# A change to a kernel

A Trainium2 kernel in Tile. Each change is traced through the code before it is run; then its result is given, and at the end why.

## The inputs

From the reference program:

~~~python
D_MODEL = 1024
BATCH = 1
SEQ = 512
DEPTH = 1
DEC_BATCH = 8
DEC_SEQ = 8
PAST_LEN = 2048
PAGE_SIZE = 128
BRANCH_W = D_MODEL // 2
N_BRANCH = 3
RET_HEADS = 4
RET_DV = BRANCH_W // RET_HEADS
RET_DK = RET_DV // 2
RET_W = RET_HEADS * RET_DV
RET_CHUNK = 128
ATT_HEADS = 8
ATT_KV_HEADS = 2
ATT_DH = BRANCH_W // ATT_HEADS
WINDOW = 128
CONV_DIM = BRANCH_W
CONV_W = 3
D_FF = 4 * D_MODEL
D_PLE = 256
EPS = 1e-6
IN_SPLITS = (RET_HEADS * RET_DK, RET_HEADS * RET_DK, RET_W, RET_W,
             ATT_HEADS * ATT_DH, ATT_KV_HEADS * ATT_DH, ATT_KV_HEADS * ATT_DH,
             CONV_DIM, CONV_DIM, CONV_DIM, N_BRANCH * D_MODEL)
N_IN = sum(IN_SPLITS)
kernel_name = 'hybrid_retention_swa_shortconv_decoder_step'
_drawn_inputs = setup_inputs
def setup_inputs(seed: int = 0) -> dict:
    key = jax.random.key(seed)
    ks = jax.random.split(key, 24)
    f32 = jnp.float32
    win = min(WINDOW, PAST_LEN)
    def nrm(k, shape, scale):
        return jax.random.normal(k, shape, f32) * scale
    def gain(k):
        return 1.0 + 0.05 * jax.random.normal(k, (DEPTH, D_MODEL), f32)
    return {
        'x_prompt': nrm(ks[0], (BATCH, SEQ, D_MODEL), 1.0),
        'x_sample': nrm(ks[1], (DEC_BATCH, DEC_SEQ, D_MODEL), 1.0),
        'p_prompt': nrm(ks[2], (DEPTH, BATCH, SEQ, D_PLE), 1.0),
        'p_sample': nrm(ks[3], (DEPTH, DEC_BATCH, DEC_SEQ, D_PLE), 1.0),
        'state_ret': nrm(ks[4], (DEPTH, DEC_BATCH, RET_HEADS, RET_DK, RET_DV), 1.0),
        'cache_win_k': nrm(ks[5], (DEPTH, DEC_BATCH, win, ATT_KV_HEADS, ATT_DH), 1.0),
        'cache_win_v': nrm(ks[6], (DEPTH, DEC_BATCH, win, ATT_KV_HEADS, ATT_DH), 1.0),
        'state_conv': nrm(ks[7], (DEPTH, DEC_BATCH, CONV_W - 1, CONV_DIM), 1.0),
        'g_mix_pre': gain(ks[8]),
        'w_in': nrm(ks[9], (DEPTH, D_MODEL, N_IN), D_MODEL ** -0.5),
        'conv_w': nrm(ks[10], (DEPTH, CONV_W, CONV_DIM), CONV_W ** -0.5),
        'attn_sinks': nrm(ks[11], (DEPTH, ATT_HEADS), 0.5),
        'w_branch': nrm(ks[12], (DEPTH, N_BRANCH, BRANCH_W, D_MODEL), BRANCH_W ** -0.5),
        'w_out': nrm(ks[13], (DEPTH, D_MODEL, D_MODEL), D_MODEL ** -0.5),
        'g_mix_post': gain(ks[14]),
        'g_ffn_pre': gain(ks[15]),
        'w_ff1': nrm(ks[16], (DEPTH, D_MODEL, D_FF), D_MODEL ** -0.5),
        'w_ff2': nrm(ks[17], (DEPTH, D_FF, D_MODEL), D_FF ** -0.5),
        'g_ffn_post': gain(ks[18]),
        'g_ple': gain(ks[19]),
        'w_ple_gate': nrm(ks[20], (DEPTH, D_MODEL, D_MODEL), D_MODEL ** -0.5),
        'w_ple_proj': nrm(ks[21], (DEPTH, D_PLE, D_MODEL), D_PLE ** -0.5),
    }
def setup_inputs(seed=0):
    import zlib
    import numpy as np
    out = dict(_drawn_inputs(seed))
    spreads = {}
    factors = {'attn_sinks': 4.232, 'g_ple': 23.482}
    for name, (base, spread) in spreads.items():
        noise = np.random.default_rng([zlib.crc32(name.encode()), seed]).standard_normal(out[name].shape)
        drawn = base * np.exp(spread * noise) if base else spread * noise
        out[name] = __import__('jax').numpy.asarray(drawn.astype(out[name].dtype))
    for name, factor in factors.items():
        out[name] = (out[name] * factor).astype(out[name].dtype)
    return out
~~~

## The kernel

This version passes the check below. Parts that the changes do not touch are left out, as marked.

~~~python
from contextlib import ExitStack
import concourse.bass as bass
import concourse.tile as tile
from concourse import mybir
from concourse._compat import with_exitstack
F32 = mybir.dt.float32
F32R = mybir.dt.float32r
AF = mybir.ActivationFunctionType
ALU = mybir.AluOpType
AX = mybir.AxisListType
P = 128
SKEW = 4
WARM = 10
T = 576
H = 288
NP = 512
EPS = 1e-6
SLOPES = [2.0 ** (-(h + 1)) for h in range(8)]
C_IDENT, C_DMASK, C_QDEC, C_KDEC, C_CDEC, C_DMS, C_QDS, C_KDS, C_DIST, C_ATTS, C_END = (
    0, 128, 640, 1152, 1156, 1158, 1414, 1446, 1478, 1734, 2118)
S_G, S_CW, S_SC, S_SINK, S_SINKS, S_END = 0, 40, 52, 116, 124, 125
def panels():
    out = []
    def cols(name, ms):
        for m in ms:
            out.append([(name, k, m) for k in range(8)])
# ... lines 27 to 56 left out
def decoder_step(ctx: ExitStack, tc: tile.TileContext, xT, pT, W, consts, smalls, s0q, s0t, ckT, cv,
                 yT, o_rp, o_rs, o_akT, o_avT, o_ck, o_cv, o_conv):
    nc = tc.nc
    V, A, G, PE = nc.vector, nc.scalar, nc.gpsimd, nc.tensor
    cpool = ctx.enter_context(tc.tile_pool(name="cpool", bufs=1))
    big = ctx.enter_context(tc.tile_pool(name="big", bufs=15))
    wst = ctx.enter_context(tc.tile_pool(name="wst", bufs=2))
    spill = ctx.enter_context(tc.tile_pool(name="spill", bufs=1, space=bass.MemoryType.DRAM))
    whi = ctx.enter_context(tc.tile_pool(name="whi", bufs=3))
    wlo = ctx.enter_context(tc.tile_pool(name="wlo", bufs=3))
    tmp = ctx.enter_context(tc.tile_pool(name="tmp", bufs=5))
    hlf = ctx.enter_context(tc.tile_pool(name="hlf", bufs=3))
    sml = ctx.enter_context(tc.tile_pool(name="sml", bufs=3))
    mixer = ctx.enter_context(ExitStack())
    mpool = mixer.enter_context(tc.tile_pool(name="mpool", bufs=1))
    bgt = mixer.enter_context(tc.tile_pool(name="bgt", bufs=5))
    psum = ctx.enter_context(tc.tile_pool(name="psum", bufs=8, space=bass.MemoryType.PSUM))
    uid = [0]
    def nm(s):
        uid[0] += 1
        return f"{s}{uid[0]}"
    def bigt(dt=F32, s="big"):
        return big.tile([P, 4, T], dt, tag="big", name=nm(s))
    def tmpt(dt=F32):
        return tmp.tile([P, T], dt, tag="tmp", name=nm("tmp"))
    def bgtile(dt=F32):
        return bgt.tile([P, 512], dt, tag="bgt", name=nm("bgt"))
    def bank(s="ps"):
        return psum.tile([P, 512], F32, tag="ps", name=nm(s))
    def halft():
        return hlf.tile([P, H], F32, tag="hlf", name=nm("hlf"))
    class Act8:
        def __init__(self, dt=F32, s="a8", n=2):
            self.t = [bigt(dt, s) for _ in range(n)]
        def __call__(self, k):
            return self.t[k // 4][:, k % 4, :]
# ... lines 93 to 96 left out
    def prep(j, pieces=1, pool=None):
        if j >= len(plan) or j in wprep:
            return
        if pool is None:
            st = wst.tile([P, 8, P], F32, tag="wst", name=nm("wst"))
        else:
            st = pool.tile([P, 8, P], F32, tag="big", name=nm("wst"))
        ph, pl = wpools[nprep[0] % len(wpools)]
        nprep[0] += 1
        hi = ph.tile([P, 8, P], F32R, tag="whi", name=nm("whi"))
        lo = pl.tile([P, 8, P], F32R, tag="wlo", name=nm("wlo"))
# ... lines 108 to 116 left out
    def wtile():
        ph, pl = wpools[nprep[0] % len(wpools)]
        nprep[0] += 1
        return (ph.tile([P, 8, P], F32R, tag="whi", name=nm("whi")), pl.tile([P, 8, P], F32R, tag="wlo", name=nm("wlo")))
    rawpools = [wst]
    nraw = [0]
    def rawtile():
        pool = rawpools[nraw[0] % len(rawpools)]
        nraw[0] += 1
        return pool.tile([P, 8, P], F32, tag="wst", name=nm("wst"))
    def whalves(raw, n=8):
        hi, lo = wtile()
        A.copy(out=hi[:, :n, :], in_=raw[:, :n, :])
        V.tensor_tensor(out=lo[:, :n, :], in0=raw[:, :n, :], in1=hi[:, :n, :].bitcast(F32), op=ALU.subtract)
        return hi, lo
    def load(dst, src):
        nc.sync.dma_start(out=dst.rearrange("p k m -> p (k m)"), in_=src)
    class Pair:
        def __init__(self, j):
            self.w = {}
            self.gen = self.prep(j)
        def prep(self, j):
            Q = 4 * P
# ... lines 140 to 161 left out
    def prep_pairs(js):
        for j in js:
            q = Pair(j)
            groups.append(q)
            yield from q.gen
    def product(bank, w, x, start):
        (hi, lo), s = w
        for j in range(4):
            xh, xl = x(j)
            for i, (lhs, rhs) in enumerate(((hi, xh), (hi, xl), (lo, xh))):
                PE.matmul(bank[:, :H], lhsT=lhs[:, s + j, :], rhs=rhs, start=start and j == 0 and i == 0,
                          stop=j == 3 and i == 2, skip_group_check=True)
    class Operands:
        def __init__(self, xh, xl):
            self.xh, self.xl = xh, xl
            self.s = []
        def make(self, src, j):
# ... lines 179 to 181 left out
            t = stmp.tile([P, 4, H], F32, tag="stmp", name=nm("stmp"))
# ... lines 183 to 191 left out
        def __call__(self, name):
            if name in ("a11", "a12", "a22"):
                k0, h = 4 * (name[2] == "2"), HS[name[1] == "2"]
                return lambda j: (self.xh(k0 + j)[:, h], self.xl(k0 + j)[:, h])
            i = ("s1", "s2", "s3", "x3").index(name)
            return lambda j: (self.s[j][0][:, i, :], self.s[j][1][:, i, :])
# ... lines 198 to 234 left out
    def need(j):
        for _ in prep(j):
            pass
    def nextw(ahead=2):
        j = pos[0]
        for q in range(j, j + ahead + 1):
            need(q)
        pos[0] += 1
        return wprep.pop(j)
    bg = []
    def pump(n=1):
        for _ in range(n):
            while bg:
                try:
                    next(bg[0])
                    break
                except StopIteration:
                    bg.pop(0)
    def drain():
        while bg:
            pump()
    HS = (slice(0, H), slice(H, T))
    def mm(w, kw, ps, xh, xl, first, last):
        hi, lo = w
        for lhs, rhs, s, e in ((hi, xh, first, False), (hi, xl, False, False), (lo, xh, False, last)):
            for i, p in enumerate(ps):
                if p is not None:
                    PE.matmul(p[:, :H], lhsT=lhs[:, kw, :], rhs=rhs[:, HS[i]], start=s, stop=e)
    def unit(w, xh, xl, kws, ks, half=None):
        ps = [bank("pm") if half in (None, i) else None for i in range(2)]
        n = len(ks)
        for q in range(n):
            mm(w, kws[q], ps, xh(ks[q]), xl(ks[q]), q == 0, q == n - 1)
            if q % 4 == 3:
                pump()
        return ps
    def kgroup(ws, xh, xl, half=None):
        ps = [[bank("pm") if half in (None, i) else None for i in range(2)] for _ in ws]
        for k in range(8):
            for w, p in zip(ws, ps):
                mm(w, k, p, xh(k), xl(k), k == 0, k == 7)
        return ps
    ones_d = cpool.tile([P, P], F32, name="ones_d")
    V.memset(ones_d, 1.0 / 1024.0)
    ones_h = mpool.tile([P, P], F32, name="ones_h")
    V.memset(ones_h, 1.0 / 128.0)
    mhalf = cpool.tile([P, 18], F32, name="mhalf")
    V.memset(mhalf, -0.5)
    A.activation(mhalf[:, 17:], mhalf[:, 17:], AF.Copy)
    warm = bank("warm")
    for _ in range(WARM):
        PE.matmul(warm[:, :P], lhsT=ones_d, rhs=ones_d, start=True, stop=True)
    sm = cpool.tile([P, S_END], F32, name="sm")
    A.dma_start(out=sm, in_=smalls)
    X = Act8(F32, "x")
    cst = mpool.tile([P, C_END], F32, name="cst")
    ident = cst[:, C_IDENT:C_IDENT + P]
    def gain(i, k):
        return sm[:, S_G + 8 * i + k:S_G + 8 * i + k + 1]
    def rsqrt(v, w, out, c=1.0):
        nb = w // 32
# ... lines 296 to 298 left out
        a = sml.tile([P, 18], F32, tag="rs_a", name=nm("rs_a"))
        b = sml.tile([P, 18], F32, tag="rs_b", name=nm("rs_b"))
        d = sml.tile([P, 18], F32, tag="rs_d", name=nm("rs_d"))
        a, b, d = a[:, :nb], b[:, :nb], d[:, :nb]
        V.tensor_scalar(a, tv[:, :, 0], EPS, None, op0=ALU.add)
        G.tensor_tensor(out=b, in0=a, in1=mhalf[:, :nb], op=ALU.pow)
        V.scalar_tensor_tensor(d, b, -0.5 * c, b, op0=ALU.mult, op1=ALU.mult)
        V.tensor_tensor(out=d, in0=d, in1=a, op=ALU.mult)
        t2 = tmpt()
        t2v = t2[:, :w].rearrange("p (b q) -> p b q", q=32)
        V.scalar_tensor_tensor(t2v, d.unsqueeze(2).to_broadcast([P, nb, 32]), 1.5 * c,
                               b.unsqueeze(2).to_broadcast([P, nb, 32]), op0=ALU.add, op1=ALU.mult)
        V.transpose(out, t2[:, :w])
    def stats(sq_sum, rb, i):
        p = bank("pb")
        PE.matmul(p[:, :H], lhsT=ones_d, rhs=sq_sum[:, HS[i]], start=True, stop=True)
        rsqrt(p[:, :H], H, rb[:, HS[i]])
    def sqsum(src, k, acc):
        if k == 0:
            A.activation(acc, src, AF.Square)
        else:
            s = tmpt()
            A.activation(s, src, AF.Square)
            V.tensor_tensor(out=acc, in0=acc, in1=s, op=ALU.add)
    def split_gain(src, gi, k, hi, lo):
        A.activation(hi, src, AF.Copy, scale=gain(gi, k))
        V.scalar_tensor_tensor(lo, src, gain(gi, k), hi.bitcast(F32), op0=ALU.mult, op1=ALU.subtract)
    def split(src, hi, lo):
        A.copy(out=hi, in_=src)
        V.tensor_tensor(out=lo, in0=src, in1=hi.bitcast(F32), op=ALU.subtract)
    def times_r(out, ps, r):
        for i in range(2):
            V.tensor_tensor(out=out[:, HS[i]], in0=ps[i][:, :H], in1=r[:, HS[i]], op=ALU.mult)
    ident_k = list(range(8))
    XH, XL = Act8(F32R, "xh"), Act8(F32R, "xl")
    ss = cpool.tile([P, T], F32, tag="ss", name="ss1")
    rb = cpool.tile([P, T], F32, tag="rb", name="rb1")
    with tc.high_priority():
# ... lines 337 to 346 left out
        for _ in prep(2, 1, big):
            pass
    ps_first = kgroup([wprep.pop(0), wprep.pop(1)], XH, XL)
    pos[0] = 2
    for k in range(8):
        sqsum(X(k), k, ss)
    def later(fs):
        for f, a in fs:
            yield
            f(*a)
    raw = []
    for ps in ps_first:
        z = tmpt()
        for i in range(2):
            A.copy(out=z[:, HS[i]], in_=ps[i][:, :H])
        raw.append(z)
    bg.append(later([(stats, (ss, rb, 0)), (stats, (ss, rb, 1))]))
    pump()
    ps_first = [unit(nextw(), XH, XL, ident_k, ident_k)]
    drain()
    nc.sync.dma_start(out=cst, in_=consts)
    def z_unit():
        if ps_first:
            return ps_first.pop(0)
        return unit(nextw(), XH, XL, ident_k, ident_k)
    rq = bigt(F32, "rq")
    rk = bigt(F32, "rk")
    rv = bigt(F32, "rv")
    rg = bigt(F32, "rg")
    G.memset(rq, 0.0)
    for t in range(2):
        for hh in range(2):
            r = slice(64 * hh, 64 * hh + 64)
            V.tensor_tensor(out=rq[r, 2 * t + hh, :], in0=raw[t][r, :], in1=rb[r, :], op=ALU.mult)
    for t in range(2):
        times_r(rk[:, t, :], z_unit(), rb)
    for t in range(4):
        times_r(rv[:, t, :], z_unit(), rb)
    for t in range(4):
        z = tmpt()
        times_r(z, z_unit(), rb)
        th = tmpt()
        A.activation(th, z, AF.Tanh, scale=0.5)
        V.scalar_tensor_tensor(rg[:, t, :], th, 1.0, z, op0=ALU.add, op1=ALU.mult)
    RH, RL = bigt(F32R, "rh"), bigt(F32R, "rl")
    def ret_out(po, w, c0):
        ov = po[:, :4 * w]
        sq = bgtile()
        A.activation(sq[:, :4 * w], ov, AF.Square)
        yield
        yield
        pn = bank("pb")
        PE.matmul(pn[:, :4 * w], lhsT=ones_h, rhs=sq[:, :4 * w], start=True, stop=True)
        rs = bgtile()
        rsqrt(pn[:, :4 * w], 4 * w, rs[:, :4 * w], 0.5)
        t1 = bgtile()
        t1v = t1[:, :4 * w].rearrange("p (h i) -> p h i", h=4)
        V.tensor_tensor(out=t1v, in0=ov.rearrange("p (h i) -> p h i", h=4), in1=rg[:, :, c0:c0 + w], op=ALU.mult)
        V.tensor_tensor(out=t1[:, :4 * w], in0=t1[:, :4 * w], in1=rs[:, :4 * w], op=ALU.mult)
        split(t1v, RH[:, :, c0:c0 + w], RL[:, :, c0:c0 + w])
    def hrow(h):
        return slice(64 * (h % 2), 64 * (h % 2) + 64)
    def ret_gen():
        vt = big.tile([P, 4, T], F32, tag="big", name="vt")
        state = None
        for c in range(4):
            cs = slice(128 * c, 128 * c + 128)
            pv = bank("pb")
            for h in range(4):
                PE.transpose(pv[:, 128 * h:128 * h + 128], rv[:, h, cs], ident)
            vc = vt[:, c, :512]
            A.copy(out=vc, in_=pv)
            pst = bank("pb")
            for h in range(4):
                PE.matmul(pst[:, 128 * h:128 * h + 128], lhsT=rk[:, h // 2, cs], rhs=rq[:, h, cs],
                          start=True, stop=True)
            st = bgtile()
            V.tensor_tensor(out=st, in0=pst, in1=cst[:, C_DMASK:C_DMASK + 512], op=ALU.mult)
            pk = bank("pb")
            for hp in range(2):
                PE.transpose(pk[:, 128 * hp:128 * hp + 128], rk[:, hp, cs], ident)
            kd = bgtile()
            V.tensor_tensor(out=kd[:, :256].rearrange("p (h d) -> p h d", h=4),
                            in0=pk[:, :256].rearrange("p (h d) -> p h d", h=4),
                            in1=cst[:, C_KDEC:C_KDEC + 4].unsqueeze(2).to_broadcast([P, 4, 64]), op=ALU.mult)
            if c:
                qd = bgtile().rearrange("p (h i) -> p h i", h=4)
                V.tensor_tensor(out=qd, in0=rq[:, :, cs],
                                in1=cst[:, C_QDEC:C_QDEC + 512].rearrange("p (h i) -> p h i", h=4), op=ALU.mult)
            yield
            yield
            po = bank("pb")
            for h in range(4):
                o = po[:, 128 * h:128 * h + 128]
                PE.matmul(o, lhsT=vc[:, 128 * h:128 * h + 128], rhs=st[:, 128 * h:128 * h + 128], start=True, stop=c == 0)
                if c:
                    PE.matmul(o, lhsT=state[:, h // 2, :], rhs=qd[:, h, :], start=False, stop=True)
            yield
            yield
            pu = bank("pb")
            for h in range(4):
                PE.matmul(pu[hrow(h), 128 * (h // 2):128 * (h // 2) + 128], lhsT=kd[:, 64 * h:64 * h + 64],
                          rhs=vc[:, 128 * h:128 * h + 128], start=True, stop=True)
            new = mpool.tile([P, 2, P], F32, tag="rstate", name=nm("rstate"), bufs=2)
            if c == 0:
                A.copy(out=new, in_=pu[:, :256].rearrange("p (h e) -> p h e", h=2))
            else:
                for hp in range(2):
                    V.scalar_tensor_tensor(new[:, hp, :], state[:, hp, :], cst[:, C_CDEC + hp:C_CDEC + hp + 1],
                                           pu[:, 128 * hp:128 * hp + 128], op0=ALU.mult, op1=ALU.add)
            state = new
            yield from ret_out(po, 128, 128 * c)
            yield
            yield
        G.dma_start(out=o_rp, in_=state)
        ts = slice(NP, T)
        pv = bank("pb")
        for h in range(4):
            PE.transpose(pv[:64, 128 * h:128 * h + 128], rv[:, h, ts], ident)
        vs = bgtile()
        A.copy(out=vs[:64, :], in_=pv[:64, :])
        pst = bank("pb")
        for h in range(4):
            PE.matmul(pst[:64, 64 * h:64 * h + 64], lhsT=rk[:, h // 2, ts], rhs=rq[:, h, ts],
                      start=True, stop=True)
        st = bgtile()
        V.tensor_tensor(out=st[:64, :256], in0=pst[:64, :256], in1=cst[:64, C_DMS:C_DMS + 256], op=ALU.mult)
        qbd = st[:, 256:].rearrange("p (h b g i) -> p h b g i", h=2, b=8, g=2)
        for h in range(4):
            V.tensor_tensor(out=qbd[:, h // 2, :, h % 2, :], in0=rq[:, h, ts].rearrange("p (b i) -> p b i", b=8),
                            in1=cst[:, C_QDS + 8 * h:C_QDS + 8 * h + 8].unsqueeze(1).to_broadcast([P, 8, 8]),
                            op=ALU.mult)
        yield
        yield
        pk = bank("pb")
        for hp in range(2):
            PE.transpose(pk[:64, 128 * hp:128 * hp + 128], rk[:, hp, ts], ident)
        ks = bgtile()
        A.copy(out=ks[:64, :256], in_=pk[:64, :256])
        po = bank("pb")
        for h in range(4):
            PE.matmul(po[:, 64 * h:64 * h + 64], lhsT=vs[:64, 128 * h:128 * h + 128], rhs=st[:64, 64 * h:64 * h + 64],
                      start=h == 0, stop=False, skip_group_check=True)
        yield
        yield
        pov = po[:, :256].rearrange("p (h b i) -> p h b i", h=4, b=8)
        for hp in range(2):
            for q in range(2):
                s0 = bgtile()
                nc.sync.dma_start(out=s0, in_=s0q[:, hp, 4 * q:4 * q + 4, :].rearrange("p b e -> p (b e)"))
                for b in range(4):
                    PE.matmul(pov[:, 2 * hp:2 * hp + 2, 4 * q + b, :], lhsT=s0[:, 128 * b:128 * b + 128],
                              rhs=qbd[:, hp, 4 * q + b, :, :], start=False, stop=True, skip_group_check=True)
                yield
                yield
        yield from ret_out(po, 64, NP)
        yield
        yield
        for h in range(4):
            kx = bgtile()
            V.tensor_tensor(out=kx[:64, :].rearrange("p (b d) -> p b d", b=8),
                            in0=ks[:64, 64 * h:64 * h + 64].unsqueeze(1).to_broadcast([64, 8, 64]),
                            in1=cst[:64, C_KDS + 8 * h:C_KDS + 8 * h + 8].unsqueeze(2).to_broadcast([64, 8, 64]),
                            op=ALU.mult)
            s0 = bgtile()
            nc.sync.dma_start(out=s0, in_=s0t[:, h, :])
            yield
            yield
            pu = bank("pb")
            PE.matmul(pu, lhsT=vs[:64, 128 * h:128 * h + 128], rhs=kx[:64, :], start=True, stop=True)
            cd = float((1.0 - 2.0 ** (-5.0 - h)) ** 8)
            V.scalar_tensor_tensor(s0, s0, cd, pu, op0=ALU.mult, op1=ALU.add)
            G.dma_start(out=o_rs[:, h, :], in_=s0)
    bg.append(ret_gen())
    CH, CL = bigt(F32R, "ch"), bigt(F32R, "cl")
    co = mpool.tile([P, 4, 18], F32, name="co")
    def conv_tile(t):
        def tap(j):
            return sm[:, S_CW + 3 * t + j:S_CW + 3 * t + j + 1]
        cc = tmpt()
        times_r(cc, z_unit(), rb)
        u = mpool.tile([P, 594], F32, tag="ubuf", name=nm("ubuf"), bufs=1)
        us = u[:, 514:].rearrange("p (b j) -> p b j", j=10)
        G.memset(u[:, 0:2], 0.0)
        G.tensor_copy(out=us[:, :, 0:2], in_=sm[:, S_SC + 16 * t:S_SC + 16 * t + 16].rearrange("p (b j) -> p b j", j=2))
        z = tmpt()
        times_r(z, z_unit(), rb)
        V.tensor_tensor(out=u[:, 2:514], in0=z[:, :NP], in1=cc[:, :NP], op=ALU.mult)
        V.tensor_tensor(out=us[:, :, 2:10], in0=z[:, NP:].rearrange("p (b j) -> p b j", j=8),
# ... lines 536 to 542 left out
        G.tensor_copy(out=co[:, t, 0:2], in_=u[:, 512:514])
        G.tensor_copy(out=co[:, t, 2:18].rearrange("p (b j) -> p b j", j=2), in_=us[:, :, 8:10])
        cb = tmpt()
        times_r(cb, z_unit(), rb)
        V.tensor_tensor(out=y, in0=y, in1=cb, op=ALU.mult)
        split(y, CH[:, t, :], CL[:, t, :])
    for t in range(4):
        conv_tile(t)
    G.dma_start(out=o_conv, in_=co)
    def grow(g):
        return slice(64 * g, 64 * g + 64)
    def softmax(sv, nh, sink):
        mx = mpool.tile([P, 8], F32, tag="mx", name=nm("mx"), bufs=3)[:, :nh]
        nmx = mpool.tile([P, 8], F32, tag="nmx", name=nm("nmx"), bufs=3)[:, :nh]
        den = mpool.tile([P, 8], F32, tag="den", name=nm("den"), bufs=3)[:, :nh]
        es = mpool.tile([P, 8], F32, tag="es", name=nm("es"), bufs=3)[:, :nh]
        V.tensor_reduce(out=mx, in_=sv, axis=AX.X, op=ALU.max)
        V.tensor_tensor(out=mx, in0=mx, in1=sink, op=ALU.max)
# ... lines 561 to 563 left out
        V.tensor_tensor(out=es, in0=sink, in1=nmx, op=ALU.add)
        A.activation(es, es, AF.Exp)
        V.tensor_tensor(out=den, in0=den, in1=es, op=ALU.add)
# ... lines 567 to 569 left out
    def att_inputs():
        akv = bigt(F32, "akv")
        ak, av = akv[:, 0, :], akv[:, 1, :]
        avt = akv[:, 2:4, :].rearrange("p a b -> p (a b)")
        aq = bigt(F32, "aq")
        times_r(ak, z_unit(), rb)
        G.dma_start(out=o_akT, in_=ak[:, 384:])
        times_r(av, z_unit(), rb)
        G.dma_start(out=o_avT, in_=av[:, 384:])
        for t in range(4):
            ps = z_unit()
            for i in range(2):
                V.scalar_tensor_tensor(aq[:, t, HS[i]], ps[i][:, :H], 0.125, rb[:, HS[i]], op0=ALU.mult, op1=ALU.mult)
        return ak, av, avt, aq
    def att_gen(ak, av, avt, aq):
        AH, AL = ahl
        for q in range(2):
            pv = bank("pb")
            cs = range(4) if q == 0 else range(4, 5)
            for i, c in enumerate(cs):
                w = 128 if c < 4 else 64
                PE.transpose(pv[:w, 128 * i:128 * i + 128], av[:, 128 * c:128 * c + w], ident)
            if q == 0:
                A.copy(out=avt[:, :512], in_=pv)
            else:
                A.copy(out=avt[:64, 512:640], in_=pv[:64, :128])
        sink = sm[:, S_SINK:S_SINK + 8]
        def scores(n):
            w = 128 if n == 0 else 256
            k0 = max(0, 128 * (n - 1))
            s = bigt(F32, "s").rearrange("p a b -> p (a b)")[:, :8 * w].rearrange("p (h k) -> p h k", h=8)
            dist = cst[:, C_DIST + 256 - w:C_DIST + 256]
            for t in range(0, 4, 2):
                p = [bank("pb") for g in range(2)]
                for i in range(2):
                    for g in range(2):
                        PE.matmul(p[g][:, i * w:i * w + w], lhsT=aq[grow(g), t + i, 128 * n:128 * n + 128],
                                  rhs=ak[grow(g), k0:k0 + w], start=True, stop=True)
                for i in range(2):
                    for g in range(2):
                        h = 4 * g + t + i
                        V.scalar_tensor_tensor(s[:, h, :], dist, -SLOPES[h], p[g][:, i * w:i * w + w],
                                               op0=ALU.mult, op1=ALU.add)
                yield
            softmax(s, 8, sink)
            return s
        def values(n, s):
            nk = 1 if n == 0 else 2
            po = bank("pb")
            todo = []
            def product():
                kh, g, sb = todo.pop(0)
                chunk = n - nk + 1 + kh
                PE.matmul(po[grow(g), :], lhsT=avt[:, 128 * chunk + 64 * g:128 * chunk + 64 * g + 64], rhs=sb,
                          start=kh == 0, stop=kh == nk - 1)
            for kh in range(nk):
                for g in range(2):
                    pt = bank("pb")
                    for t in range(4):
                        PE.transpose(pt[:, 128 * t:128 * t + 128], s[:, 4 * g + t, 128 * kh:128 * kh + 128], ident)
                    sb = bgtile()
                    A.copy(out=sb, in_=pt)
                    if todo:
                        product()
                    todo.append((kh, g, sb))
                    yield
            product()
            pv = po.rearrange("p (t q) -> p t q", t=4)
            cs = slice(128 * n, 128 * n + 128)
            split(pv, AH[:, :, cs], AL[:, :, cs])
        ckv = bigt(F32, "ckv").rearrange("p a b -> p (a b)")[:, :2048]
        ck = ckv[:, :1024].rearrange("p (b s) -> p b s", b=8)
        cvv = ckv[:, 1024:].rearrange("p (b s) -> p b s", b=8)
        nc.sync.dma_start(out=ck, in_=ckT)
        nc.sync.dma_start(out=cvv, in_=cv)
        aqs = avt[:, 640:896]
        V.tensor_copy(out=aqs.rearrange("p (b t i) -> p t b i", b=8, t=4),
                      in_=aq[:, :, NP:].rearrange("p t (b i) -> p t b i", b=8))
        yield
        sq = [bgtile()[:, :384].rearrange("p (n k) -> p n k", n=2) for _ in range(2)]
        for q in range(2):
            p = bank("pb")
            for n in (2 * q, 2 * q + 1):
                c0 = 192 * (n % 2)
                for j in range(4):
                    b, g = 2 * n + j // 2, j % 2
                    lhs = aqs[grow(g), 32 * b:32 * b + 32]
                    PE.matmul(p[32 * j:32 * j + 32, c0:c0 + 128], lhsT=lhs, rhs=ck[grow(g), b, :], start=True, stop=True,
                              tile_position=(64 * g, 32 * j))
                for j in range(4):
                    b, g = 2 * n + j // 2, j % 2
                    lhs = aqs[grow(g), 32 * b:32 * b + 32]
                    PE.matmul(p[32 * j:32 * j + 32, c0 + 128:c0 + 192], lhsT=lhs, rhs=ak[grow(g), NP:], start=True,
                              stop=True, tile_position=(64 * g, 32 * j))
            pq = p[:, :384].rearrange("p (n k) -> p n k", n=2)
            V.tensor_tensor(out=sq[q][:, :, :128], in0=pq[:, :, :128],
                            in1=cst[:, C_ATTS:C_ATTS + 128].unsqueeze(1).to_broadcast([P, 2, 128]), op=ALU.add)
            V.tensor_tensor(out=sq[q][:, :, 128:], in0=pq[:, :, 128:],
                            in1=cst[:, C_ATTS + 128 + 128 * q:C_ATTS + 256 + 128 * q].rearrange("p (n k) -> p n k", n=2),
                            op=ALU.add)
            softmax(sq[q], 2, sm[:, S_SINKS:S_SINKS + 1].to_broadcast([P, 2]))
            yield
        yield
        pt = bank("pb")
        for n in range(4):
            PE.transpose(pt[:, 128 * n:128 * n + 128], sq[n // 2][:, n % 2, :128], ident)
        sc = bgtile()
        A.copy(out=sc, in_=pt)
        pt = bank("pb")
        for n in range(4):
            PE.transpose(pt[:64, 128 * n:128 * n + 128], sq[n // 2][:, n % 2, 128:], ident)
        sn = bgtile()
        A.copy(out=sn[:64, :], in_=pt[:64, :])
        yield
        po = bank("pb")
        snv = sn.rearrange("p (n b g c) -> p n b g c", n=4, b=2, g=2)
        for g in range(2):
            PE.matmul(po[grow(g), :256].rearrange("p (a c) -> p a c", a=8), lhsT=avt[:64, 512 + 64 * g:576 + 64 * g],
                      rhs=snv[:64, :, :, g, :].rearrange("p n b c -> p (n b) c"),
                      start=True, stop=False, skip_group_check=True)
        for b in range(8):
            for g in range(2):
                c0 = 128 * (b // 2) + 64 * (b % 2) + 32 * g
                PE.matmul(po[grow(g), 32 * b:32 * b + 32], lhsT=cvv[:, b, 64 * g:64 * g + 64], rhs=sc[:, c0:c0 + 32],
                          start=False, stop=True, skip_group_check=True)
        pv = po[:, :256].rearrange("p (b t i) -> p t b i", b=8, t=4)
        y = bgtile()
        yv = y[:, :256].rearrange("p (t b i) -> p t b i", t=4, b=8)
        A.copy(out=yv, in_=pv)
        y4 = y[:, :256].rearrange("p (t c) -> p t c", t=4)
        split(y4, AH[:, :, NP:], AL[:, :, NP:])
        G.dma_start(out=o_ck, in_=ck[:, :, 8:])
        G.dma_start(out=o_cv, in_=cvv[8:, :, :])
# ... lines 703 to 711 left out
    for n, name in enumerate(("conv", "ret", "att")):
        if n == 1:
            att_in = att_inputs()
            drain()
            ahl = bh_bl["att"] = bigt(F32R, "ah"), bigt(F32R, "al")
            bg.append(att_gen(*att_in))
        if n == 2:
            drain()
            MH, ML = Act8(F32R, "mh"), Act8(F32R, "ml")
        bh, bl = bh_bl[name]
        wb = None
        for m in range(8):
            gps = unit(nextw(), XH, XL, ident_k, ident_k)
            z = tmpt()
            times_r(z, gps, rb)
            A.activation(z, z, AF.Tanh, scale=0.5)
            if m % 2 == 0:
# ... lines 729 to 739 left out
    xhi = ctx.enter_context(tc.tile_pool(name="xhi", bufs=2))
    xlo = ctx.enter_context(tc.tile_pool(name="xlo", bufs=2))
    xst = ctx.enter_context(tc.tile_pool(name="xst", bufs=2))
    stmp = ctx.enter_context(tc.tile_pool(name="stmp", bufs=1))
# ... lines 744 to 749 left out
    def pp_inputs():
        php = bigt(F32R, "php")
        PH, PL = php[:, 0:2, :], php[:, 2:4, :]
        for k in range(2):
            t = tmpt()
            nc.sync.dma_start(out=t, in_=pT[:, k, :])
            A.activation(PH[:, k, :], t, AF.Copy, scale=0.5)
            V.scalar_tensor_tensor(PL[:, k, :], t, 0.5, PH[:, k, :].bitcast(F32), op0=ALU.mult, op1=ALU.subtract)
        return PH, PL
    def pp_unit(w, m, pp, PH, PL):
        ps = unit(w, lambda k: PH[:, k, :], lambda k: PL[:, k, :], [2 * m, 2 * m + 1], range(2))
        for i in range(2):
            A.copy(out=pp[:, m, HS[i]], in_=ps[i][:, :H])
    def addsq(ssx, src, i, first):
        if first:
            A.activation(ssx[:, HS[i]], src, AF.Square)
        else:
            t = halft()
            A.activation(t, src, AF.Square)
            V.tensor_tensor(out=ssx[:, HS[i]], in0=ssx[:, HS[i]], in1=t, op=ALU.add)
    def handover(hin, lin, evac, src, gn, tag, nxt):
        php = pp_inputs()
        pp = bigt(F32, "pp")
        pps.append(pp)
        XH, XL = Act8(F32R, "xh" + tag), Act8(F32R, "xl" + tag)
        ra = cpool.tile([P, T], F32, tag="rb", name="ra" + tag)
        rn = cpool.tile([P, T], F32, tag="rn", name="rn" + tag)
        ssn = cpool.tile([P, T], F32, tag="ssn", name="ssn" + tag)
        def residual(i, ks):
            with tc.high_priority():
                for k in ks:
                    h, t = HS[i], halft()
                    V.tensor_tensor(out=t, in0=src(k)[:, h], in1=ra[:, h], op=ALU.mult)
                    V.tensor_tensor(out=X1(k)[:, h], in0=X1(k)[:, h], in1=t, op=ALU.add)
                    split_gain(X1(k)[:, h], gn, k, XH(k)[:, h], XL(k)[:, h])
        def squares(i):
            for k in range(8):
                addsq(ssn, X1(k)[:, HS[i]], i, k == 0)
# ... lines 788 to 806 left out
        w, pa, pb = [], [], []
        for q in range(SKEW):
            w.append(nextw(2 if q < 2 else 0))
            residual(1, (2 * q, 2 * q + 1))
            pa.append(unit(w[q], XH, XL, ident_k, ident_k, 0))
            if q == 2:
                squares(0)
# ... lines 814 to 816 left out
        for q in range(SKEW):
            pb.append(unit(w[q], XH, XL, ident_k, ident_k, 1))
            if q == 1:
                stats(ssn, rn, 0)
# ... lines 821 to 823 left out
        need(pos[0] + 1)
        bg.append(later([(stats, (ssn, rn, 1))]))
        pump()
        p4 = unit(nextw(), XH, XL, ident_k, ident_k)
        for q in range(SKEW):
            nxt(q, pb[q], rn, 1)
        for i in range(2):
            nxt(SKEW, p4, rn, i)
        return XH, XL, rn
    mix = Act8(F32, "mix")
    def evac_mix(m, ps, half=None):
        for i in range(2):
            if half in (None, i):
                A.activation(mix(m)[:, HS[i]], ps[i][:, :H], AF.Copy, scale=gain(1, m))
                addsq(evac_mix.ss, ps[i][:, :H], i, m == 0)
    evac_mix.ss = cpool.tile([P, T], F32, tag="ss", name="ss2")
# ... lines 840 to 842 left out
    def evac_f(m, ps, half=None, c=3):
        for i in range(2):
            if half in (None, i):
                fm = f(m)[:, HS[i]]
                if c == 0:
                    A.copy(out=fm, in_=ps[i][:, :H])
                else:
                    V.tensor_tensor(out=fm, in0=fm, in1=ps[i][:, :H], op=ALU.add)
                if c == 3:
                    addsq(evac_f.ss, fm, i, m == 0)
                    A.activation(fm, fm, AF.Copy, scale=gain(3, m))
    evac_f.ss = cpool.tile([P, T], F32, tag="ss", name="ss4")
    def evac_a(m, ps, r, half=None):
        h = slice(0, T) if half is None else HS[half]
        t = tmpt()
        for i in range(2):
            if half in (None, i):
                V.scalar_tensor_tensor(t[:, HS[i]], ps[i][:, :H], 0.0, r[:, HS[i]], op0=ALU.max, op1=ALU.mult)
        A.activation(fhl[0](m)[:, h], t[:, h], AF.Square)
        V.tensor_tensor(out=t[:, h], in0=t[:, h], in1=t[:, h], op=ALU.mult)
        V.tensor_tensor(out=fhl[1](m)[:, h], in0=t[:, h], in1=fhl[0](m)[:, h].bitcast(F32), op=ALU.subtract)
    def evac_y(m, ps, r, i):
        z = halft()
        V.tensor_tensor(out=z, in0=ps[i][:, :H], in1=r[:, HS[i]], op=ALU.mult)
        A.activation(z, z, AF.Tanh, scale=0.5)
        V.scalar_tensor_tensor(z, z, 1.0, pps[m // 4][:, m % 4, HS[i]], op0=ALU.add, op1=ALU.mult)
        V.tensor_tensor(out=X1(m)[:, HS[i]], in0=X1(m)[:, HS[i]], in1=z, op=ALU.add)
        nc.sync.dma_start(out=yT[:, m, HS[i]], in_=X1(m)[:, HS[i]])
    ts = {}
    def done_a(q, which):
        m, i = q.n + 4 * (which[2] == "2"), int(which[1]) - 1
        first = (q.n, m) not in ts
        t = ts.setdefault((q.n, m), tmpt() if first else None)
        h = t[:, HS[i]]
        if i == 0:
            src = (q.a if m < 4 else q.b)[:, :H]
        else:
# ... lines 880 to 883 left out
            src = h
        V.scalar_tensor_tensor(h, src, 0.0, rb[:, HS[i]], op0=ALU.max, op1=ALU.mult)
        if not first:
            del ts[(q.n, m)]
            A.activation(fhl[0](m), t, AF.Square)
            A.activation(t, t, AF.Square)
            V.tensor_tensor(out=fhl[1](m), in0=t, in1=fhl[0](m).bitcast(F32), op=ALU.subtract)
    dx = spill.tile([P, 8, T], F32, name="dx")
    dpp = spill.tile([P, 4, T], F32, name="dpp")
    def gained(k, out):
        A.activation(out, X1(k), AF.Copy, scale=gain(2, k))
# ... lines 895 to 897 left out
    for c in range(4):
        if c == 0:
            XH, XL, rb = handover(MH, ML, evac_mix, mix, 2, "2", evac_a)
            G.dma_start(out=dpp, in_=pps[0])
            ops = Operands(XH, XL)
            for m in range(SKEW + 1, 8):
                evac_a(m, unit(nextw(), XH, XL, ident_k, ident_k), rb)
                ops.make(gained, m - SKEW - 1)
        else:
# ... lines 907 to 913 left out
        for m in range(8 if c < 3 else 8 - SKEW):
# ... lines 915 to 922 left out
            if c == 3 and m == 0:
                X1 = Act8(F32, "x1")
                pps[0] = bigt(F32, "pp")
                for k in range(2):
                    nc.sync.dma_start(out=X1.t[k], in_=dx[:, 4 * k:4 * k + 4, :])
                nc.sync.dma_start(out=pps[0], in_=dpp)
    XH, XL, rb = handover(*fhl, evac_f, f, 4, "3", evac_y)
    for m in range(SKEW + 1, 8):
        if m == 7:
            w = nextw()
            ps = [unit(w, XH, XL, ident_k, ident_k, i)[i] for i in range(2)]
        else:
            ps = unit(nextw(), XH, XL, ident_k, ident_k)
        for i in range(2):
            evac_y(m, ps, rb, i)
def _constants():
    import numpy as np
    c = np.zeros((P, C_END), np.float64)
    lg = np.log1p(-np.exp2(-5.0 - np.arange(4)))
    i = np.arange(128)
    c[:, C_IDENT:C_IDENT + P] = np.eye(P)
    diff = i[None, :] - i[:, None]
    for h in range(4):
        c[:, C_DMASK + 128 * h:C_DMASK + 128 * h + 128] = np.where(diff >= 0, np.exp(lg[h] * np.maximum(diff, 0)), 0) / 8
        r = slice(64 * (h % 2), 64 * (h % 2) + 64)
        c[:, C_QDEC + 128 * h:C_QDEC + 128 * h + 128] = np.exp(lg[h] * (i + 1.0))
        c[:, C_KDEC + h] = np.exp(lg[h] * (127.0 - i)) / 8
        c[r, C_CDEC + h // 2] = np.exp(lg[h] * 128)
        j = np.arange(64)
        same = (j[:, None] // 8 == j[None, :] // 8) & (j[None, :] >= j[:, None])
        c[:64, C_DMS + 64 * h:C_DMS + 64 * h + 64] = np.where(
            same, np.exp(lg[h] * np.maximum(j[None, :] - j[:, None], 0)), 0) / 8
        c[:, C_QDS + 8 * h:C_QDS + 8 * h + 8] = np.exp(lg[h] * (np.arange(8) + 1.0))
        c[:64, C_KDS + 8 * h:C_KDS + 8 * h + 8] = np.where(
            j[:, None] // 8 == np.arange(8)[None, :], np.exp(lg[h] * (7.0 - j % 8))[:, None], 0) / 8
    dist = 128 + i[:, None] - np.arange(256)[None, :]
    c[:, C_DIST:C_DIST + 256] = np.where((dist >= 0) & (dist < 128), dist, 1e32)
    for p in range(P):
        j, t, q = p // 32, (p % 32) // 8, p % 8
        slope = SLOPES[4 * (j % 2) + t]
        for n in range(4):
            b = 2 * n + j // 2
            o = C_ATTS + 128 + 64 * n
            dc = 128 + q - i
            c[p, C_ATTS:C_ATTS + 128] = np.where(dc < 128, -slope * dc, -1e30)
            k = np.arange(64)
            dn = q - k % 8
            c[p, o:o + 64] = np.where((k // 8 == b) & (dn >= 0), -slope * dn, -1e30)
    return c.astype(np.float32)
_OUTS = [("yT", (P, 8, T)), ("o_rp", (P, 2, P)), ("o_rs", (P, 4, 512)), ("o_akT", (P, 192)), ("o_avT", (P, 192)),
         ("o_ck", (P, 8, 120)), ("o_cv", (120, 8, P)), ("o_conv", (P, 4, 18))]
def kernel(x_prompt, x_sample, p_prompt, p_sample, state_ret, cache_win_k, cache_win_v, state_conv,
# ... lines 975 to 980 left out
    def feature_major(xp, xs):
        x = np.concatenate([a(xp).reshape(NP, -1), a(xs).reshape(T - NP, -1)], axis=0)
        return np.ascontiguousarray(x.T.reshape(-1, P, T).transpose(1, 0, 2))
    w = a(w_in)[0]
    heads = [64 * (4 * g + t) + d for t in range(4) for g in range(2) for d in range(64)]
    wb = a(w_branch)[0]
    mats = {
        "rq": w[:, 0:256], "rk": w[:, 256:512], "rv": w[:, 512:1024], "rg": w[:, 1024:1536],
        "aq": w[:, 1536:2048][:, heads], "ak": w[:, 2048:2176], "av": w[:, 2176:2304],
        "cb": w[:, 2304:2816], "cc": w[:, 2816:3328], "ch": w[:, 3328:3840],
# ... lines 991 to 995 left out
    W = np.empty((len(plan), P, 8, P), np.float32)
    for j, tiles in enumerate(plan):
# ... lines 998 to 1018 left out
    arrays = {n: np.ascontiguousarray(v) for n, v in arrays.items()}
    nc = _bacc.Bacc("TRN2", target_bir_lowering=False, num_devices=1, dynamic_dma_scratch_size=2048)
    args = [nc.dram_tensor("in_" + n, v.shape, F32, kind="ExternalInput").ap() for n, v in arrays.items()]
    args += [nc.dram_tensor("out_" + n, s, F32, kind="ExternalOutput").ap() for n, s in _OUTS]
# ... lines 1023 to 1028 left out
    for new, old in ((o["o_akT"], o["o_ck"].transpose(1, 2, 0)), (o["o_avT"], o["o_cv"].transpose(1, 0, 2))):
        new = new.T
        win.append((new[:128].reshape(1, 1, 128, 2, 64),
                    np.concatenate([old, new[128:].reshape(8, 8, P)], axis=1).reshape(1, 8, 128, 2, 64)))
    conv = o["o_conv"]
# ... lines 1034 to 1037 left out
    outs = (y[:NP].reshape(1, NP, 1024), y[NP:].reshape(8, 8, 1024), ret_p, win[0][0], win[1][0], conv_p,
            ret_s, win[0][1], win[1][1], conv_s)
    return tuple(np.ascontiguousarray(v) for v in outs)
~~~

## The check

Each version is built for the chip and then run in the instruction-level simulator with its race detector on. The run must end, and the outputs must be finite and agree with the reference within bounds. A version can fail by a data race, a semaphore race, a deadlock, NaN or inf, wrong values, a read of memory that it has not written, or a refusal by the build. The simulator fills memory that was never written with NaN and refuses most reads of bytes that still belong to an earlier tile. Tile gives a tile its slot at its first write; tiles of one tag take their slots in the order in which the code first writes them, while other ready work may be reordered; a deadlock over slots is found when the kernel is built. The race detector takes semaphore waits and drains, with what follows from them, as order. Queue order serves between TensorE's matmuls and transposes, except in the row-tile case below; on another engine it does not order a compute instruction's write after an earlier compute instruction's read, whatever the distance. It also counts as data races, when nothing orders them, two engines on one PSUM bank and 32-partition quadrant, reads included; two matmuls from different row tiles of one tiling mode into one bank and quadrant; and two Pool instructions in which different Q7 cores both read or both write the same 16 partitions, the cores being counted from each operand's start partition. A wait on an engine's compute instruction covers its earlier compute instructions. Most reads of SBUF or PSUM bytes last written under another tensor's name are refused, padding included.

## Change 1, to the kernel above

~~~diff
--- before.py
+++ after.py
@@ -369,15 +369,12 @@
         if ps_first:
             return ps_first.pop(0)
         return unit(nextw(), XH, XL, ident_k, ident_k)
-    rq = bigt(F32, "rq")
-    rk = bigt(F32, "rk")
+    rqk = bigt(F32, "rqk")
+    rq, rk = rqk[:, :2, :], rqk[:, 2:, :]
     rv = bigt(F32, "rv")
     rg = bigt(F32, "rg")
-    G.memset(rq, 0.0)
     for t in range(2):
-        for hh in range(2):
-            r = slice(64 * hh, 64 * hh + 64)
-            V.tensor_tensor(out=rq[r, 2 * t + hh, :], in0=raw[t][r, :], in1=rb[r, :], op=ALU.mult)
+        V.tensor_tensor(out=rq[:, t, :], in0=raw[t], in1=rb, op=ALU.mult)
     for t in range(2):
         times_r(rk[:, t, :], z_unit(), rb)
     for t in range(4):
@@ -406,6 +403,8 @@
         split(t1v, RH[:, :, c0:c0 + w], RL[:, :, c0:c0 + w])
     def hrow(h):
         return slice(64 * (h % 2), 64 * (h % 2) + 64)
+    def odd(a, q):
+        return a.rearrange("p (t q i) -> p t q i", t=2, q=2)[:, :, q, :]
     def ret_gen():
         vt = big.tile([P, 4, T], F32, tag="big", name="vt")
         state = None
@@ -416,12 +415,14 @@
                 PE.transpose(pv[:, 128 * h:128 * h + 128], rv[:, h, cs], ident)
             vc = vt[:, c, :512]
             A.copy(out=vc, in_=pv)
-            pst = bank("pb")
+            pst = [bank("pb") for _ in range(2)]
             for h in range(4):
-                PE.matmul(pst[:, 128 * h:128 * h + 128], lhsT=rk[:, h // 2, cs], rhs=rq[:, h, cs],
-                          start=True, stop=True)
+                PE.matmul(pst[h % 2][:, 128 * (h // 2):128 * (h // 2) + 128], lhsT=rk[hrow(h), h // 2, cs],
+                          rhs=rq[hrow(h), h // 2, cs], start=True, stop=True)
             st = bgtile()
-            V.tensor_tensor(out=st, in0=pst, in1=cst[:, C_DMASK:C_DMASK + 512], op=ALU.mult)
+            for q in range(2):
+                V.tensor_tensor(out=odd(st, q), in0=pst[q][:, :256].rearrange("p (t i) -> p t i", t=2),
+                                in1=odd(cst[:, C_DMASK:C_DMASK + 512], q), op=ALU.mult)
             pk = bank("pb")
             for hp in range(2):
                 PE.transpose(pk[:, 128 * hp:128 * hp + 128], rk[:, hp, cs], ident)
@@ -430,9 +431,9 @@
                             in0=pk[:, :256].rearrange("p (h d) -> p h d", h=4),
                             in1=cst[:, C_KDEC:C_KDEC + 4].unsqueeze(2).to_broadcast([P, 4, 64]), op=ALU.mult)
             if c:
-                qd = bgtile().rearrange("p (h i) -> p h i", h=4)
+                qd = bgtile()[:, :256].rearrange("p (t i) -> p t i", t=2)
                 V.tensor_tensor(out=qd, in0=rq[:, :, cs],
-                                in1=cst[:, C_QDEC:C_QDEC + 512].rearrange("p (h i) -> p h i", h=4), op=ALU.mult)
+                                in1=cst[:, C_QDEC:C_QDEC + 256].rearrange("p (t i) -> p t i", t=2), op=ALU.mult)
             yield
             yield
             po = bank("pb")
@@ -440,7 +441,7 @@
                 o = po[:, 128 * h:128 * h + 128]
                 PE.matmul(o, lhsT=vc[:, 128 * h:128 * h + 128], rhs=st[:, 128 * h:128 * h + 128], start=True, stop=c == 0)
                 if c:
-                    PE.matmul(o, lhsT=state[:, h // 2, :], rhs=qd[:, h, :], start=False, stop=True)
+                    PE.matmul(o, lhsT=state[hrow(h), h // 2, :], rhs=qd[hrow(h), h // 2, :], start=False, stop=True)
             yield
             yield
             pu = bank("pb")
@@ -465,16 +466,20 @@
             PE.transpose(pv[:64, 128 * h:128 * h + 128], rv[:, h, ts], ident)
         vs = bgtile()
         A.copy(out=vs[:64, :], in_=pv[:64, :])
-        pst = bank("pb")
+        pst = [bank("pb") for _ in range(2)]
         for h in range(4):
-            PE.matmul(pst[:64, 64 * h:64 * h + 64], lhsT=rk[:, h // 2, ts], rhs=rq[:, h, ts],
-                      start=True, stop=True)
+            PE.matmul(pst[h % 2][:64, 64 * (h // 2):64 * (h // 2) + 64], lhsT=rk[hrow(h), h // 2, ts],
+                      rhs=rq[hrow(h), h // 2, ts], start=True, stop=True)
         st = bgtile()
-        V.tensor_tensor(out=st[:64, :256], in0=pst[:64, :256], in1=cst[:64, C_DMS:C_DMS + 256], op=ALU.mult)
+        for q in range(2):
+            V.tensor_tensor(out=odd(st[:64, :256], q), in0=pst[q][:64, :128].rearrange("p (t i) -> p t i", t=2),
+                            in1=odd(cst[:64, C_DMS:C_DMS + 256], q), op=ALU.mult)
         qbd = st[:, 256:].rearrange("p (h b g i) -> p h b g i", h=2, b=8, g=2)
+        G.memset(st[:, 256:], 0.0)
         for h in range(4):
-            V.tensor_tensor(out=qbd[:, h // 2, :, h % 2, :], in0=rq[:, h, ts].rearrange("p (b i) -> p b i", b=8),
-                            in1=cst[:, C_QDS + 8 * h:C_QDS + 8 * h + 8].unsqueeze(1).to_broadcast([P, 8, 8]),
+            V.tensor_tensor(out=qbd[hrow(h), h // 2, :, h % 2, :],
+                            in0=rq[hrow(h), h // 2, ts].rearrange("p (b i) -> p b i", b=8),
+                            in1=cst[hrow(h), C_QDS + 8 * h:C_QDS + 8 * h + 8].unsqueeze(1).to_broadcast([64, 8, 8]),
                             op=ALU.mult)
         yield
         yield
@@ -616,24 +621,21 @@
         def values(n, s):
             nk = 1 if n == 0 else 2
             po = bank("pb")
-            todo = []
-            def product():
-                kh, g, sb = todo.pop(0)
+            def products(kh, sb):
                 chunk = n - nk + 1 + kh
-                PE.matmul(po[grow(g), :], lhsT=avt[:, 128 * chunk + 64 * g:128 * chunk + 64 * g + 64], rhs=sb,
-                          start=kh == 0, stop=kh == nk - 1)
+                for g in range(2):
+                    PE.matmul(po[grow(g), :], lhsT=avt[:, 128 * chunk + 64 * g:128 * chunk + 64 * g + 64], rhs=sb[g],
+                              start=kh == 0, stop=kh == nk - 1)
             for kh in range(nk):
+                sb = []
                 for g in range(2):
                     pt = bank("pb")
                     for t in range(4):
                         PE.transpose(pt[:, 128 * t:128 * t + 128], s[:, 4 * g + t, 128 * kh:128 * kh + 128], ident)
-                    sb = bgtile()
-                    A.copy(out=sb, in_=pt)
-                    if todo:
-                        product()
-                    todo.append((kh, g, sb))
+                    sb.append(bgtile())
+                    A.copy(out=sb[g], in_=pt)
                     yield
-            product()
+                products(kh, sb)
             pv = po.rearrange("p (t q) -> p t q", t=4)
             cs = slice(128 * n, 128 * n + 128)
             split(pv, AH[:, :, cs], AL[:, :, cs])
@@ -945,7 +947,7 @@
     for h in range(4):
         c[:, C_DMASK + 128 * h:C_DMASK + 128 * h + 128] = np.where(diff >= 0, np.exp(lg[h] * np.maximum(diff, 0)), 0) / 8
         r = slice(64 * (h % 2), 64 * (h % 2) + 64)
-        c[:, C_QDEC + 128 * h:C_QDEC + 128 * h + 128] = np.exp(lg[h] * (i + 1.0))
+        c[r, C_QDEC + 128 * (h // 2):C_QDEC + 128 * (h // 2) + 128] = np.exp(lg[h] * (i + 1.0))
         c[:, C_KDEC + h] = np.exp(lg[h] * (127.0 - i)) / 8
         c[r, C_CDEC + h // 2] = np.exp(lg[h] * 128)
         j = np.arange(64)
~~~

### Trace

1. The diff, hunk by hunk.
- Hunk 1: `rq` and `rk` become halves of one `big` tile `rqk` [128,4,576]. `G.memset(rq, 0.0)` goes. `rq[:, t, :]` holds two heads stacked by partition.
- Hunk 2: new view `odd(a, q)`, columns split `(t q i)` with t=2, q=2.
- Hunk 3: prompt scores contract over 64 partitions `hrow(h)`, into two `ps` banks `pst[h % 2]`. The mask multiply is split by q.
- Hunk 4: `qd` shrinks to [128,2,128] and reads `cst[:, C_QDEC:C_QDEC + 256]`.
- Hunk 5: the state matmul into `po` reads `state[hrow(h), h // 2, :]` and `qd[hrow(h), h // 2, :]`, so K=64.
- Hunk 6: sample scores split over two banks; `G.memset(st[:, 256:], 0.0)`; `qbd` written on `hrow(h)` only.
- Hunk 7: `values` issues both `g` products after both `bgt` copies.
- Hunk 8: the `C_QDEC` constant is laid out by `r` and `h // 2`.

2. Hunk 1, coverage and removed waits. `rq[:, t, :]` for t=0,1 is written on all 128 partitions from `raw[t]` and `rb`; both SBUF inputs start at partition 0. `times_r(rk[:, t, :], ...)` fills indices 2 and 3 of `rqk`, both halves `HS[0]`, `HS[1]`. Every byte read later is written under the name `rqk`. The removed memset supplied the zeros of the foreign 64 rows; steps 3 to 6 and 8 follow each reader that relied on them. Tag `big` needs one slot fewer.

3. Hunk 3, prompt scores, any chunk c.
- h=0: rows 0-63, `pst[0][:, 0:128]`.
- h=1: rows 64-127, `pst[1][:, 0:128]`.
- h=2: rows 0-63, `pst[0][:, 128:256]`.
- h=3: rows 64-127, `pst[1][:, 128:256]`.

Do two row tiles meet in one bank? No: `pst[0]` sees only rows 0-63 and `pst[1]` only rows 64-127, and two live PSUM tiles do not share a bank. `lhsT` and `rhs` start on the same partition in each call. `odd(st, q)[:, t, :]` is columns 128·(2t+q), that is head 2t+q, and `pst[q]` column block t holds head 2t+q. The mask view uses the same split. For q=0,1 all 512 columns of `st` are written, so values and coverage agree with the old layout.

4. Hunks 4 and 8. The constant for head h now sits at rows `r`, columns `C_QDEC + 128 * (h // 2)`. Then `qd[p, t, i] = rq[p, t, cs][i] * decay` with head 2t for p<64 and head 2t+1 for p≥64, which matches the stacking of `rq`. Columns 896 to 1151 of `cst` stay zero and have no printed reader. `state[hrow(h), h // 2, :]` is where `pu[hrow(h), 128 * (h // 2): ...]` put head h. The arithmetic of hunk 5 is therefore the old one with the zero rows dropped.

5. Hunk 5, the bank `po`. For c=0 only the four K=128 matmuls run, so nothing new happens. For c=1 the TensorE sequence into the single tile `po = bank("pb")` is:
- h=0: K=128 `start=True` into columns 0-127; then K=64, rows 0-63, same columns.
- h=1: K=128 into columns 128-255; then K=64, rows 64-127.
- h=2: K=128 into columns 256-383; then K=64, rows 0-63.
- h=3: K=128 into columns 384-511; then K=64, rows 64-127.

Each K=64 matmul has `lhsT` [64,128], so M=128 and the output covers all four quadrants of `po`. The Trainium skill, page "TensorE: Matmul & The Clock Gate", states that the row position of a tile follows the start partition of `lhsT` and `rhs`. So h=0 runs on row tile 0 and h=1 on row tile 64, both in the 64-row by 128-column mode, both into one bank and every quadrant. Before the change these matmuls were K=128 and used no row tile.

6. What orders the h=0 state matmul against the h=1 state matmul? The Trainium skill, page "PSUM — Partial Sum Buffer", states that different row tiles may not use one bank at the same time and that software must synchronise them. The check accepts queue order between TensorE instructions except across row tiles, and takes only waits and drains as order. Between the two lies one instruction, the K=128 matmul for h=1. It is neither a wait nor a drain. Its inputs `vc` and `st`, like `state` and `qd`, come from ScalarE and VectorE instructions that precede the whole `po` loop, so a wait on them says nothing about the h=0 matmul having finished. Tile gives two TensorE writes into one tile queue order only. No reader of `po` falls inside the loop: `ret_out(po, ...)` comes after all eight matmuls. The pair is unordered on every schedule, and so are h=1/h=2 and h=2/h=3, again at c=2 and c=3. One doubt stays: the intervening matmul belongs to another tiling mode, and whether such a mode switch separates the two row-tile writes, the Trainium skill does not say. By the check's stated rule it does not.

7. Written-bits in `po`. `start=True` for h=1 clears the bits of the whole bank after the h=0 group is complete, and the state matmul for h=1 adds on columns that its own K=128 matmul just set. In issue order the sums are right, so no separate value fault arises here.

8. Hunk 6. Banks: h even goes to `pst[0][:64, 64 * (h // 2): ...]` from rows 0-63, h odd to `pst[1]` from rows 64-127, one row tile per bank. `odd(st[:64, :256], q)` has i=64 and matches `pst[q][:64, :128]`. `G.memset(st[:, 256:], 0.0)` is a GpSimd write to SBUF, which is legal, and covers all 128 partitions of columns 256-511. The four VectorE writes to `qbd[hrow(h), ...]` overlap it and get Tile's write-after-write wait. For odd h both SBUF inputs start at partition 64, the same quadrant. The later K=128 matmuls with `rhs=qbd[:, hp, 4 * q + b, :, :]` read zeros in the foreign rows, as before. Its neighbours in program order on GpSimd are DMA issues and the memset and copies of `conv_tile`, on other tiles.

9. Slots in `ret_gen`. Tag `ps` has 8 slots. `pst[0]` and `pst[1]` are released by the two mask multiplies with no `yield` in between, and the surrounding `unit` holds two banks. Peak demand rises by one short-lived bank whose release needs only VectorE work traced directly after it. The count of `bgt` tiles per chunk is unchanged.

10. Hunk 7. For n≥1: kh=0 copies `sb[0]`, `sb[1]`, then issues g=0 into `po[0:64]` and g=1 into `po[64:128]` with `start=True`; kh=1 repeats with `start=False`. The order of the products is (0,0), (0,1), (1,0), (1,1), as before. All are K=128 on one row tile and differ by column tile. The two groups occupy different quadrants, so neither clears the other's bits. Two `bgt` tiles are live at once out of 5, the same as with `todo`. The lines that drive `values` are left out of `att_gen` and are not assessed.

11. Weighing. Layouts, coverage, operand rules and slots close in steps 2 to 4 and 7 to 10. The change separates row tiles by bank for both score matmuls, but leaves the state matmuls of alternating row tiles in the one bank `po` with no wait between them. That conflict is independent of the schedule and is first met at chunk c=1, between h=0 and h=1. The forecast is a PSUM bank conflict reported as a data race; the version passes only if the K=128 matmul in between counts as order.

Verdict before the run: it fails with a data race (chance of passing: 27 in 100).

### Result

The version failed with a data race.

~~~text
PsumBankConflict: PSUM bank conflict (core 0): PE WRITE(pb175_1381) and the earlier PE WRITE(pb175_1381) both use PSUM bank 4, partitions 0-31, and nothing orders them: the earlier instruction is PE instruction #883 and engine PE is only synchronized with PE instructions through #833. PSUM collision: two Tensor Engine matmuls from different row tiles (stationary operands at SBUF partitions 0 and 64, tiling mode 64x128) write the same PSUM bank quadrant (partitions 0-127 and 0-127) without ordering. The PE array runs different row tiles of one tiling mode concurrently; on trn2 this is NRT error 1004 (PSUM_COLLISION) at 4 or more fp32 columns per matmul and silently wrong sums at 1-2 columns.
Prior Instruction I-1383 :  PE Matmult wait:S[DVE_49]>=113 out=[dt.float32@pb175_1381_set:[[512, 128], [1, 128]]] in=[dt.float32@bgt167_1309_set:[[512, 64], [1, 128]], dt.float32@rstate138_1141_set:[[256, 64], [1, 128]]] start_tensor_calc=False stop_tensor_calc=True tile_size=(64, 128) tile_position=(0, 0) 
Current Instruction I-1385 :  PE Matmult out=[dt.float32@pb175_1381_set+128:[[512, 128], [1, 128]]] in=[dt.float32@bgt167_1309_set+32768:[[512, 64], [1, 128]], dt.float32@rstate138_1141_set+16384:[[256, 64], [1, 128]]] start_tensor_calc=False stop_tensor_calc=True tile_size=(64, 128) tile_position=(64, 0) 
~~~

## Trying a fix

Steps 5 and 6 found it: I-1383 and I-1385 are the h=0 and h=1 state matmuls into `po` (pb175_1381), mode 64x128, at partitions 0 and 64. Full-depth products over a zero-padded `qd` use no alternating row tiles; rerouting `po` to two banks would also alter `ret_out`.

~~~diff
--- before.py
+++ after.py
@@ -432,7 +432,10 @@
                             in1=cst[:, C_KDEC:C_KDEC + 4].unsqueeze(2).to_broadcast([P, 4, 64]), op=ALU.mult)
             if c:
-                qd = bgtile()[:, :256].rearrange("p (t i) -> p t i", t=2)
-                V.tensor_tensor(out=qd, in0=rq[:, :, cs],
-                                in1=cst[:, C_QDEC:C_QDEC + 256].rearrange("p (t i) -> p t i", t=2), op=ALU.mult)
+                qd = bgtile().rearrange("p (h i) -> p h i", h=4)
+                G.memset(qd, 0.0)
+                for h in range(4):
+                    V.tensor_tensor(out=qd[hrow(h), h, :], in0=rq[hrow(h), h // 2, cs],
+                                    in1=cst[hrow(h), C_QDEC + 128 * (h // 2):C_QDEC + 128 * (h // 2) + 128],
+                                    op=ALU.mult)
             yield
             yield
@@ -442,5 +445,5 @@
                 PE.matmul(o, lhsT=vc[:, 128 * h:128 * h + 128], rhs=st[:, 128 * h:128 * h + 128], start=True, stop=c == 0)
                 if c:
-                    PE.matmul(o, lhsT=state[hrow(h), h // 2, :], rhs=qd[hrow(h), h // 2, :], start=False, stop=True)
+                    PE.matmul(o, lhsT=state[:, h // 2, :], rhs=qd[:, h, :], start=False, stop=True)
             yield
             yield
~~~

All eight matmuls into `po` now have K=128, so no row tiles alternate there. `qd` is zeroed on every partition before each head's 64 rows are filled, and the other head's state rows multiply zeros. Its `bgt` slot keeps its size and the count stays. `rqk`, the stacked decay constants and the split score banks remain. The remaining risk is a fault in the later sample or attention hunks, which the first error hid; the trace found none. Chance of passing: 90 in 100.

The patched version passed the check.

The pass confirms that full-depth state products remove the conflict, and that the remaining hunks hold together with them in the check; no hunk was tested alone, and the patched version was not run on a chip. The patch cures the fault. It gives up the 64-partition state product and the narrower `qd`, adding a `G.memset` and three more multiplies per chunk from c=1. The printed code shows no second place to mend.

## Why change 1 failed

The deciding rule stands in the check and in the Trainium skill, page "PSUM — Partial Sum Buffer": different row tiles of one tiling mode may not write one bank and quadrant at once, and software must order them. Before the change the zeroed `rq` let every state matmul run at K=128, on no row tile.

On a chip an overlap at 128 columns raises error 1004; whether the K=128 matmul between keeps the two apart stays open (not run).

The trace in hindsight. Steps 5 and 6 decided it and hold. Step 8's list of GpSimd neighbours is incomplete: it leaves out the `G.tensor_tensor` with `op=ALU.pow` in `rsqrt`, which `ret_out` reaches in every chunk; that instruction works on other tiles, so the step's conclusion stands. The result settles the doubt of step 6 for the check: the intervening K=128 matmul does not count as order; for the chip it stays open. Step 10 left the omitted lines of `att_gen` that drive `values` unassessed, and step 9 rested on an estimate of live banks rather than a count; the patched version keeps hunk 7 and the two-bank scores of hunks 3 and 6, and passes. The runs showed no second fault.

To carry over. When a change cuts a matmul's contraction from 128 zero-padded partitions to a 64-partition slice, list every such matmul with its operand start partition and its PSUM tile, accumulating ones included, and check that no bank and quadrant is written from two row tiles of one tiling mode without a wait or a drain that orders the two writes. A full-size matmul issued in between does not count as order for the check.
